# A change to a kernel

A Trainium2 kernel in raw Bass. Each change is traced through the code before it is run; then its result is given, and at the end why.

## The inputs

From the reference program:

~~~python
D_MODEL = 1024
BATCH = 1
SEQ = 512
DEPTH = 1
ROPE_THETA = 500000.0
EPS = 1e-6
Q_BLOCK = 128
NEG = -1e30
MLA_HEADS = 8
MLA_NOPE = 64
MLA_ROPE = 32
MLA_QK = MLA_NOPE + MLA_ROPE
MLA_V = 64
MLA_Q_LORA = 768
MLA_KV_LORA = 256
NSA_HEADS = 8
NSA_KV_GROUPS = 2
NSA_REP = NSA_HEADS // NSA_KV_GROUPS
NSA_HEAD = 64
NSA_ROT = NSA_HEAD // 4
CMP_LEN = 32
CMP_STRIDE = 16
CMP_HIDDEN = 256
SEL_LEN = 64
SEL_TOP = 8
SEL_Q_BLOCK = 64
WINDOW = 256
N_NSA_BRANCH = 3
FORCE_BONUS = 1e4
KV_W = NSA_KV_GROUPS * NSA_HEAD
N_BRANCH = 2
D_FF = -(-8 * D_MODEL // (3 * 256)) * 256
N_MOD = 6
IN_SIZES = (MLA_Q_LORA, MLA_KV_LORA, MLA_ROPE, NSA_HEADS * NSA_HEAD,
            KV_W, KV_W, KV_W, KV_W, KV_W, KV_W,
            NSA_HEADS * N_NSA_BRANCH, D_MODEL, D_MODEL)
D_IN = sum(IN_SIZES)
DEPTH_2 = 2
HEAD_DIM = 64
N_HEADS = D_MODEL // HEAD_DIM
N_HEADS_A = N_HEADS // 4
N_HEADS_B = N_HEADS // 4
N_HEADS_C = N_HEADS - N_HEADS_A - N_HEADS_B
WIDTH_A = N_HEADS_A * HEAD_DIM
def setup_inputs(seed=0):
    out = dict(first_inputs(seed))
    for name, value in second_inputs(seed + 1).items():
        if name != "x":
            out[name + "_2"] = value
    return out
def setup_inputs(seed=0):
    import zlib
    import numpy as np
    out = dict(_drawn_inputs(seed))
    spreads = {}
    factors = {'norm1_gain': 8.0,
     'mla_q_a_gain': 8.0,
     'mla_kv_a_gain': 8.0,
     'mla_q_gain': 8.0,
     'mla_k_gain': 8.0,
     'nsa_q_gain': 8.0,
     'nsa_kc_gain': 8.0,
     'nsa_ks_gain': 8.0,
     'nsa_kw_gain': 8.0,
     'cmp_pos_k': 8.0,
     'cmp_w1_k': 3.048,
     'cmp_w2_k': 3.172,
     'cmp_pos_v': 4.097,
     'norm2_gain': 7.092,
     'g_mix_2': 2.992,
     'lambda_k1_2': 4.108,
     'lambda_q2_2': 2.84,
     'g_diff_2': 42.848,
     'g_ffn_2': 7.945,
     'conv_b_2': 15.498,
     'g_final_2': 22.924}
    for name, (base, spread) in spreads.items():
        noise = np.random.default_rng([zlib.crc32(name.encode()), seed]).standard_normal(out[name].shape)
        drawn = base * np.exp(spread * noise) if base else spread * noise
        out[name] = __import__('jax').numpy.asarray(drawn.astype(out[name].dtype))
    for name, factor in factors.items():
        out[name] = (out[name] * factor).astype(out[name].dtype)
    return out
~~~

## The kernel

This version passes the check below. Parts that the changes do not touch are left out, as marked.

~~~python
import math
from contextlib import ExitStack
import numpy as np
import concourse.bass as bass
from concourse import mybir
D_MODEL, SEQ = 1024, 512
P = 128
KD = D_MODEL // P
TT = SEQ // P
LAYERS = 2
MLA_HEADS, MLA_NOPE, MLA_ROPE, MLA_V = 8, 64, 32, 64
MLA_QK = MLA_NOPE + MLA_ROPE
Q_LORA, KV_LORA = 768, 256
# ... lines 14 to 21 left out
D_FF = 2816
FB = D_FF // P
SLAB, PIECE = 2048, 512
# ... lines 25 to 27 left out
TAIL = 312
# ... lines 29 to 32 left out
N_IN, N_TAIL, N_QB, N_KVB, N_GATE, N_OM, N_ON, N_WOUT = 8, 2, 3, 1, 8, 2, 2, 4
N_UP, N_DOWN, N_IN2 = D_FF // 128, FB // 2, 12
# ... lines 35 to 38 left out
HALVED = N_UP - 4
OPERAND = {"M1": "A11", "M5": "S1", "M4": "A22", "M6": "S2", "M2": "A12", "M3": "S4", "M7": "S3"}
RING = 8
class Products:
    def __init__(self, n_slabs):
        self.order = []
        for n in range(n_slabs + 1):
            if n < n_slabs:
                self.order += [("M1", n), ("M5", n)]
            if n > 0:
                self.order.append(("M4", n - 1))
# ... lines 50 to 55 stand in the diff
            done += what != "M4"
            vec += OPERAND[what] in ("S1", "S4")
            pool += OPERAND[what] in ("A11", "S2", "A12", "S3")
            self.done.append(done)
            self.pool_low.append(pool)
            self.dve_low.append(vec)
PRODUCTS = Products(HALVED)
COLS = {}
for _name, _n in (("norm1", KD), ("norm2", KD), ("q_a", Q_LORA // P), ("kv_a", KV_LORA // P),
                  ("mix", LAYERS * KD), ("ffn", LAYERS * KD), ("final", KD), ("ada_b", N_ADA),
                  ("conv_w", LAYERS * 3 * 2 * FB), ("conv_b", LAYERS * 2 * FB)):
# ... lines 67 to 85 left out
def build(nc, xT_d, slabs_d, ada_d, c_d, cols_d, rows_d, consts_d, strips_d, pos_d, cpos_d,
# ... lines 87 to 91 left out
    with ctx:
# ... lines 93 to 97 left out
        raw = sb("raw", [P, 2, SLAB])
        w_hi = sb("w_hi", [P, 2, SLAB], f32r)
        w_lo = sb("w_lo", [P, 2, SLAB], f32r)
# ... lines 101 to 117 left out
        def at(name, offset, shape, dt=f32):
# ... lines 119 to 255 left out
        slab_loaded = [sem("slab_loaded0"), sem("slab_loaded1")]
        hi_done, slab_split, slab_used = sem("hi_done"), sem("slab_split"), sem("slab_used")
# ... lines 258 to 304 left out
        w_summed, op_hi, op_pool_low, op_dve_low = sem("w_summed"), sem("op_hi"), sem("op_pool_low"), sem("op_dve_low")
        op_used, snapped = sem("op_used"), sem("snapped")
        c11_taken, c12_taken, c21_taken, c22_taken = (sem("c11_taken"), sem("c12_taken"), sem("c21_taken"),
                                                      sem("c22_taken"))
        gates_silu, pair_done, b_hi_ready, b_low_ready = (sem("gates_silu"), sem("pair_done"), sem("b_hi_ready"),
                                                          sem("b_low_ready"))
        stored = sem("stored")
        UP0 = N_IN + N_TAIL + N_QB + N_KVB + N_GATE + N_OM + N_ON + N_WOUT
# ... lines 313 to 319 stand in the diff
            if name[0] == "S":
                return w_sums[int(name[1]) - 1]
            r, c = int(name[1]) - 1, int(name[2]) - 1
            return slab_blocks(n)[:, 4 * c:4 * c + 4, 128 * r:128 * r + 128]
        def slab_blocks(n):
            return raw[:, (HALVED0 + n) % 2, :].rearrange("p (k f) -> p k f", k=KD)
        def halves_of(n):
# ... lines 327 to 329 left out
        def _(sp):
# ... lines 331 to 333 left out
            def load_slab(slot, n):
                src = slabs_d[n] if isinstance(n, int) else slabs_d[ds(n, 1)].rearrange("o p f -> (o p) f")
                sp.dma_start(raw[:, slot, :], src).then_inc(slab_loaded[slot], 16)
            def load_ada(slot, n, home):
                sp.dma_start(home[:, slot, :], ada_d[n]).then_inc(ada_loaded[slot], 16)
# ... lines 339 to 360 left out
            def two_slabs(i):
                for s in (0, 1):
                    sp.wait_ge(slab_split, 2 * i + (s - 1))
                    load_slab(s, 2 * i + s)
            def some_ada(o, part, home, first=None, ks=range(KD)):
                for k in ks:
                    if o + k >= 2:
                        sp.wait_ge(ada_used, o + k - 1)
                    if first and k < 2:
                        sp.wait_ge(*first)
                    load_ada(k % 2, KD * part + k, home)
            for s in (0, 1):
                sp.wait_ge(slab_split, s + 1)
# ... lines 374 to 379 left out
            some_ada(0, 3, ada_late, first=(mla_q_ready, 1))
            some_ada(KD, 2, aux, first=(attended, 1), ks=range(4))
            gates2 = 2 * gates0 + 4
            for q in range(6):
                sp.wait_ge(slab_split, gates2 + q - 1)
# ... lines 385 to 390 left out
            for i in range(4):
                some_ada(3 * KD, 5, ada_last, first=(slab_used, up0 + N_UP), ks=(2 * i, 2 * i + 1))
# ... lines 393 to 396 left out
            sp.wait_ge(slab_split, N_SLABS - 2)
            load_slab(0, N_SLABS - 1)
            first = KD * (4 + LAYERS) + 4
            for k in range(0, KD, 2):
                sp.wait_ge(part_ready, first + k + 2)
                sp.dma_start(out_d[:, k:k + 2, :], t3[:, k:k + 2, :]).then_inc(stored, 16)
            sp.wait_ge(stored, 16 * KD // 2)
        @block.gpsimd
        def _(pool):
            nc.gpsimd.memset(zero_c[:], 0.0).then_inc(zero_ready, 1)
            pool.wait_ge(zero_ready, 1)
            zero = zero_c[:, 0:1].to_broadcast([P, SLAB])
# ... lines 409 to 420 stand in the diff
                    high = nc.gpsimd.tensor_tensor(w_hi[:, slot, c], raw[:, slot, c], zero[:, 0:c.stop - c.start], ALU.add)
                high.then_inc(hi_done, 1)
                pool.wait_ge(hi_done, n + (1 - own.skipped))
                for c in cuts:
                    low = nc.gpsimd.tensor_tensor(w_lo[:, slot, c], raw[:, slot, c], w_hi[:, slot, c].bitcast(f32),
                                                  ALU.subtract)
                low.then_inc(slab_split, 1)
            def halved_low():
                for j, (what, n) in enumerate(PRODUCTS.order):
                    name = OPERAND[what]
                    if name in ("S1", "S4"):
                        continue
                    if name == "A22":
                        pool.wait_ge(w_summed, 4 * n + 4)
# ... lines 435 to 441 stand in the diff
                def low(j):
                    pool.wait_ge(piece_hi, 4 * n + j + 1)
                    nc.gpsimd.tensor_tensor(w_lo[:, n, cuts[j]], raw[:, n, cuts[j]], w_hi[:, n, cuts[j]].bitcast(f32),
                                            ALU.subtract).then_inc(piece_split, 1)
                for j in range(4):
                    nc.gpsimd.tensor_tensor(w_hi[:, n, cuts[j]], raw[:, n, cuts[j]], zero[:, 0:PIECE], ALU.add
                                            ).then_inc(piece_hi, 1)
                    if j > 0:
                        low(j - 1)
                pool.drain().then_inc(hi_done, 1)
                low(3)
                pool.drain().then_inc(slab_split, 1)
# ... lines 454 to 458 left out
            def rotate(x, tmp, n):
# ... lines 460 to 470 left out
                nc.gpsimd.tensor_tensor(x1, a, b, ALU.subtract)
# ... lines 472 to 500 left out
            with pool.Fori(1, N_IN // 2) as i:
                for s in (0, 1):
                    split(s, 2 * i + s, i, piece=PIECE)
            for n in range(N_IN, 2 * n_pieces):
                split(n % 2, n, n // 2, piece=PIECE,
                      size=4 * TAIL if n < N_IN + N_TAIL else 2 * Q_LORA if n < N_IN + N_TAIL + N_QB else SLAB)
            for s in (0, 1):
                split(s, 2 * n_pieces + s, n_pieces)
            mla_heads()
            def run(n0, n1):
                if n0 % 2:
                    split(1, n0, n0 // 2)
                    n0 += 1
                with pool.Fori(n0 // 2, n1 // 2) as i:
                    for s in (0, 1):
                        split(s, 2 * i + s, i)
                if n1 % 2:
                    split(0, n1 - 1, n1 // 2)
            mlp0 = 2 * n_pieces + N_GATE + N_OM + N_ON + N_WOUT
            at = 2 * n_pieces + 2
            for n in [mlp0] + [mlp0 + N_UP + N_DOWN + layer * PER_LAYER + first for layer in range(LAYERS)
                               for first in (0, N_IN2 + N_WOUT)]:
                run(at, n)
                at = n + (4 if (n - mlp0 - N_UP - N_DOWN) % PER_LAYER == N_IN2 + N_WOUT else 2)
                for k in range(n, at):
                    split(k % 2, k, k // 2, piece=PIECE)
# ... lines 527 to 533 stand in the diff
            def __init__(self):
                self.meets = self.slab = self.drain = self.norms = self.bank = 0
                self.tile = self.value = self.map = self.pair = self.acopies = self.dcopies = 0
                self.turn = self.turn_a = self.turn_d = self.part = self.ffn = self.conv = 0
                self.x = self.free = self.pairs = self.roots = self.mixes = 0
        def meeting(name, eng, at_):
            def meet(n=1):
# ... lines 541 to 546 left out
        def slab_view(t, slot, k, n):
            return t[:, slot, 0:k * n].rearrange("p (k n) -> p k n", k=k)
        TURN_LAG, PAIR_LAG, COMBINE_LAG = 3, 5, 2
        S_BANKS, PT_BANKS, O_BANKS = 4, 2, 2
        M_SLOTS, P_SLOTS, PT_SLOTS, P_PAIRS = 2, 4, 3, 8
        FILL = (6, 1, 1, 1, 1)
        FILL_2 = (1, 1, 1, 1, 1, 1)
        class Plan:
            def __init__(self, jobs):
                self.scores, self.values, self.sums = [], [], []
                for m, jb in enumerate(jobs):
                    self.sums.append([sum(len(x["q"]) for x in jobs[:m]) + c for c in range(len(jb["q"]))])
                tiles, m = [], 0
                while m < len(jobs):
                    group = [m + 1, m] if m + 1 < len(jobs) and is_pair(jobs[m + 1]) else [m]
                    for j in (3, 0, 2, 1):
                        for g in group:
                            for c in range(len(jobs[g]["q"])):
                                self.scores.append((g, c, j, len(group) > 1))
                            tiles.append((g, j, len(self.scores) - 1))
# ... lines 567 to 575 left out
                value_of = {t[0:2]: v for v, t in enumerate(self.values)}
                at_job = [[v for v, t in enumerate(self.values) if t[0] == m] for m in range(len(jobs))]
                self.first, self.last = {vs[0] for vs in at_job}, {vs[-1] for vs in at_job}
                self.slots, self.before, last = [], [], {}
                self.masks, self.masked_before, last_mask = [], [], {}
                taken = {"pair": 0, "beside": 0, "alone": 0}
                for i, (m, c, j, woven) in enumerate(self.scores):
                    kind = "pair" if is_pair(jobs[m]) else "beside" if woven else "alone"
                    base, size = {"pair": (0, P_PAIRS), "beside": (P_PAIRS, 2), "alone": (0, P_SLOTS)}[kind]
                    slot = base + taken[kind] % size
                    taken[kind] += 1
                    self.slots.append(slot)
                    self.before.append(last.get(slot))
                    last[slot] = value_of[m, j]
                    slot = i % (M_SLOTS + 1 if woven else M_SLOTS)
# ... lines 591 to 707 left out
        def _(pe):
# ... lines 709 to 728 left out
            def mean_of_first(t):
                def after(b):
# ... lines 731 to 739 left out
            def slab_tokens(slot, hi, lo, k0, nk, n, banks, halves, start, stop, ready=None,
# ... lines 741 to 743 left out
                for k in range(nk):
# ... lines 745 to 754 left out
                    if k == nk - 1:
                        last.then_inc(slab_used, 1)
                    if between:
                        between(k)
            def chunk(bank0, ready=None, banks_ready=None, between=None, n=512):
                for s in (0, 1):
                    pe.wait_ge(slab_split, at_.slab + 1)
# ... lines 762 to 774 left out
            def input_tokens(hi, lo, n_chunks, t, inside):
# ... lines 776 to 786 left out
                def two(i, first, last=False):
                    for par in (0, 1):
# ... lines 789 to 792 left out
                        for s in (0, 1):
                            pe.wait_ge(slab_split, 4 * i + (at_.slab + 2 * par + s + 1))
                            slab_tokens((at_.slab + s) % 2, hi, lo, 4 * s, 4, 512, 4 * par, 1, s == 0, s == 1,
                                        ready if first and par == 0 else None,
                                        drained if first and s == par == 0 else None,
# ... lines 798 to 806 left out
            def slab_features(slot, nk, n, hi_k, lo_k, bank_of, start, stop, ready=None, bank_ready=None,
                              order=None, banks_signal=False, after=None, first_signal=None):
# ... lines 809 to 825 left out
                last.then_inc(slab_used, 1)
            def project(hi, lo, n, ready, bank_ready=None, after=None, by_bank=1, first=0):
                for s in range(first, n):
                    pe.wait_ge(slab_split, at_.slab + 1)
                    slab_features(at_.slab % 2, 2, 1024, lambda k: hi[:, 2 * s + k, :], lambda k: lo[:, 2 * s + k, :],
                                  lambda b: b, s == 0, s == n - 1, ready=lambda k: ready(2 * s + k),
                                  bank_ready=bank_ready if s == 0 else None, banks_signal=s == n - 1,
                                  order=range(KD) if s == n - 1 or s < by_bank - 1 else None,
                                  after=after if s == n - 1 else None)
                    at_.slab += 1
            def project_ffn(t, mean):
# ... lines 837 to 841 left out
                def one(slot, n, k0, start, stop):
                    pe.wait_ge(slab_split, n + 1)
# ... lines 844 to 847 left out
                    slab_features(slot, 2, 1024, lambda k: part(a_hi, k), lambda k: part(a_lo, k),
                                  lambda b: b, start, stop, bank_ready=bank_ready if start else None,
                                  order=(4, 5, 6, 7, 2, 0, 3, 1) if start else range(KD) if stop else None,
# ... lines 851 to 862 left out
            def project_halves(t):
                base, par = at_.slab, at_.slab % 2
                def bank_ready(b):
                    if b > 3:
                        pe.wait_ge(c11_taken, HALVED)
                    elif b > 1:
                        pe.wait_ge(c12_taken, HALVED if b == 2 + (HALVED - 1) % 2 else HALVED - 1)
                    else:
                        pe.wait_ge(c21_taken, HALVED if b == (HALVED - 1) % 2 else HALVED - 1)
                for s in range(N_DOWN):
                    pe.wait_ge(slab_split, base + s + 1)
                    if s == 0:
                        pe.wait_ge(b_low_ready, 2)
                    slab_features((par + s) % 2, 2, 1024, lambda k: b_hi[:, 2 * s + k, :], lambda k: b_lo[:, 2 * s + k, :],
# ... lines 877 to 879 left out
                                  order=(4, 6, 7, 5, 2, 3, 0, 1) if s == 0 else range(KD) if s == N_DOWN - 1 else None,
                                  banks_signal=s == N_DOWN - 1)
                at_.slab += N_DOWN
            def up_halves():
# ... lines 884 to 896 left out
                for j, (what, n) in enumerate(PRODUCTS.order):
                    if what == "M4":
                        pe.wait_ge(slab_split, HALVED0 + n + 1)
                        pe.wait_ge(c22_taken, n + 1)
                    elif what in ("M5", "M3"):
                        pe.wait_ge(op_dve_low, PRODUCTS.dve_low[j])
                    else:
                        pe.wait_ge(op_pool_low, PRODUCTS.pool_low[j])
                    if n == 0 and what in ("M5", "M6", "M7", "M4"):
                        pe.wait_ge(part_low, at_.part + {"M5": 1, "M6": 3, "M7": 2, "M4": 4}[what])
# ... lines 907 to 921 left out
                    if what in ("M6", "M3", "M7"):
                        pe.wait_ge(snapped, 3 * n + {"M6": 1, "M3": 2, "M7": 3}[what])
                    out = PS[:, 4 + n % 4 if what == "M2" else 2 + n % 2 if what in ("M5", "M3") else n % 2, 0:256]
                    wh, wl = ring_slot(w_hi, j), ring_slot(w_lo, j)
                    for k in range(4):
                        xh, xl = moving(what, k)
                        first = what in ("M1", "M5", "M2") and k == 0
# ... lines 929 to 931 left out
                    last.then_inc(slab_used if what == "M4" else op_used, 1)
                at_.part += 4
                at_.slab += N_UP
            def feature_slab_fill(slot, quarter, n, hi, lo, ready=None, first_signal=None, bank_ready=None):
                pe.wait_ge(slab_split, n + 1)
                slab_features(slot, 8, 256, lambda k: hi[:, k, :], lambda k: lo[:, k, :],
                              lambda b: 2 * quarter + b, True, True, ready=ready, bank_ready=bank_ready,
                              order=(0, 1) if first_signal and not ready else None, first_signal=first_signal)
# ... lines 940 to 1204 left out
            for s in range(N_QB):
                pe.wait_ge(slab_split, at_.slab + 1)
# ... lines 1207 to 1210 left out
            pe.wait_ge(slab_split, at_.slab + 1)
            wh, wl = slab_view(w_hi, at_.slab % 2, 2, 1024), slab_view(w_lo, at_.slab % 2, 2, 1024)
            for tt in range(TT):
# ... lines 1214 to 1225 left out
                last.then_inc(kv_done if tt < TT - 1 else slab_used, 1)
# ... lines 1227 to 1260 left out
            project(OnT_hi, OnT_lo, N_ON, lambda k: None,
                    lambda b: pe.wait_ge(bank_free, at_.free + b + 1))
            project(m_hi, m_lo, N_WOUT, part_waits(),
                    lambda b: pe.wait_ge(bank_free, at_.free + 8 + b + 1), mean_of_first(t3), by_bank=2)
# ... lines 1265 to 1275 left out
            for layer in range(LAYERS):
# ... lines 1277 to 1326 left out
                order = [i for _, i, _ in O2_TURNS] + [3]
# ... lines 1328 to 1340 left out
                pe.wait_ge(slab_split, at_.slab + 1)
                slab_features(at_.slab % 2, 2, 1024, lambda k: o_hi[:, k, :], lambda k: o_lo[:, k, :],
                              lambda b: b, True, False, ready=lambda k: pe.wait_ge(turned_dve, base + order.index(k) + 1),
                              bank_ready=o2_banks, order=(0, 1, 2, 4, 5, 6, 7, 3), after=last_turn)
                at_.slab += 1
                project(o_hi, o_lo, N_WOUT, lambda k: pe.wait_ge(turned_dve, base + order.index(k) + 1),
                        None, first=1)
# ... lines 1348 to 1351 left out
        def _(act):
# ... lines 1353 to 1370 left out
            def high_parts(t, hi, shift=None):
                for k in range(KD):
                    act.wait_ge(part_ready, at_.part + k + 1)
                    if shift is None:
                        A(hi[:, k, :], t[:, k, :], ACT.Copy).then_inc(part_hi, 1)
# ... lines 1376 to 1378 left out
            def gained(t, hi, gain):
                A(small[:, 8:9], eps_c, ACT.Sqrt)
                for k in range(KD):
                    act.wait_ge(x_ready, at_.x + k + 1)
                    A(PS[:, k, :] if k in (0, 2, 4) else t[:, k, :], xT[:, k, :], ACT.Square).then_inc(sq_ready, 1)
                    A(hi[:, k, :], xT[:, k, :], ACT.Copy, scale=gain[:, k:k + 1]).then_inc(gain_hi, 1)
# ... lines 1385 to 1393 left out
            def evacuate(dst, n_chunks):
                act.wait_ge(tok_inv, at_.mixes)
                with act.Fori(0, n_chunks // 2) as i:
                    for par in (0, 1):
                        act.wait_ge(slab_used, 4 * i + (at_.slab + 2 * par + 2))
                        evacuate_one(dst, 2 * i + par, 4 * par)
                if n_chunks % 2:
                    act.wait_ge(slab_used, at_.slab + 2 * n_chunks)
                    evacuate_one(dst, n_chunks - 1, 0)
                at_.slab += 2 * n_chunks
            def turn(items):
                for n, (_, w, acts, _) in enumerate(items):
                    if acts:
                        act.wait_ge(turned, at_.turn + n + 1)
                    for dst, scale in acts:
                        A(dst, PS[0:w, n % 8, :], ACT.Copy, scale=scale).then_inc(turned_act, 1)
                at_.turn += len(items)
            def turn_split_high(items, bank0=0):
                for n, (_, hi, lo, gain) in enumerate(items):
                    act.wait_ge(turned, at_.turn + n + 1)
                    A(hi, PS[:, (bank0 + n) % 8, :], ACT.Copy, scale=1.0 if gain is None else gain).then_inc(turned_act, 1)
# ... lines 1415 to 1417 left out
            def attend(jobs, ring, also=None, late=None):
# ... lines 1419 to 1421 left out
                for step in range(plan.steps):
                    if step < n:
# ... lines 1424 to 1426 left out
                        if plan.before[step] is not None:
                            act.wait_ge(probsT_ready, v0 + plan.before[step] + 1)
# ... lines 1429 to 1435 left out
                    for v in plan.turns.get(step, ()):
# ... lines 1437 to 1443 left out
                        A(turned_slot(ring, v, 128 * nb), PS[:, S_BANKS + v % PT_BANKS, 0:128 * nb],
                          ACT.Copy).then_inc(copied_act, 1)
# ... lines 1446 to 1463 left out
            for k in range(KD):
# ... lines 1465 to 1469 left out
                if k == 2:
                    A(inv_rms[:], PS[:, 4, :], ACT.Copy).then_inc(inv_kept, 1)
# ... lines 1472 to 1474 left out
            def take(c, bank0, n):
                act.wait_ge(slab_used, n)
                A(z[:, c, :, :], PS[:, bank0:bank0 + 4, :], ACT.Copy).then_inc(banks_drained, 1)
# ... lines 1478 to 1484 left out
            A(c_stage[:, :, :, 1, :], staged, ACT.Copy).then_inc(stage_ready, 1)
# ... lines 1486 to 1488 left out
            for n in (0, 2):
                act.wait_ge(cmp_turned, n + 1)
                A(c_kT[:, n, :], PS[:, n, :], ACT.Copy).then_inc(cmp_act, 1)
# ... lines 1492 to 1520 left out
            for n in (0, 2):
                act.wait_ge(nsa_turned, n + 1)
                for dst, scale in nsa_parts(n):
                    A(dst, PS[:, n, :], ACT.Copy, scale=scale).then_inc(nsa_act, 1)
            act.wait_ge(ck_turned, 1)
            A(c_kkT[:], PS[:, 0, 0:N_PAIR], ACT.Copy).then_inc(ckk_ready, 1)
# ... lines 1527 to 1548 left out
            for r in (0, 1):
                act.wait_ge(c_valued, r + 1)
                A(*take_compressed(r), ACT.Copy).then_inc(c_taken_act, 1)
            act.wait_ge(slab_used, N_IN + N_TAIL)
            A(z_tail[:], PS[:, 0:4, 0:TAIL], ACT.Copy).then_inc(banks_drained, 1)
# ... lines 1554 to 1560 left out
            act.wait_ge(slab_used, at_.slab)
# ... lines 1562 to 1568 left out
            def take_kv(tt):
                if tt < TT - 1:
                    act.wait_ge(kv_done, tt + 1)
                else:
                    act.wait_ge(slab_used, at_.slab + N_KVB)
# ... lines 1574 to 1576 left out
                A(kv_x[:, tt, :, MLA_QK:], src[:, :, MLA_NOPE:], ACT.Copy).then_inc(kv_taken, 1)
# ... lines 1578 to 1585 left out
            def mla_also(step):
# ... lines 1587 to 1597 left out
                if step - 1 in mla_step and mla_step[step - 1] % 2 == 0:
                    n = mla_step[step - 1]
                    act.wait_ge(mla_turned, n + 1)
                    A(mla_turns[n][1], PS[0:MLA_QK, 3, :], ACT.Copy, scale=q_gain[0:MLA_QK, :]).then_inc(mla_act, 1)
# ... lines 1602 to 1607 left out
            for q in range(N_GATE):
                act.wait_ge(slab_used, at_.slab + q + 1)
# ... lines 1610 to 1612 left out
            for k in range(KD):
                act.wait_ge(part_ready, at_.part + k + 1)
                A(m_hi[:, k, :], PS[:, k, :] if k < 2 else mrg[:, k, :], ACT.Copy).then_inc(part_hi, 1)
            at_.part += KD
            at_.slab += N_GATE + N_OM + N_ON + N_WOUT
            def early_parts(t, gain):
                A(small[:, 8:9], eps_c, ACT.Sqrt)
                for k in range(KD):
                    act.wait_ge(x_ready, at_.x + k + 1)
                    A(PS[:, k, :] if k in (0, 2, 4) else t[:, k, :], xT[:, k, :], ACT.Square).then_inc(sq_ready, 1)
                    A(u_hi[:, k, :], xT[:, k, :], ACT.Copy, scale=gain[:, k:k + 1]).then_inc(early_hi, 1)
# ... lines 1624 to 1629 left out
            def mlp_halves():
# ... lines 1631 to 1635 left out
                for n, i in enumerate((0, 2, 1, 3)):
                    act.wait_ge(part_ready, at_.part + n + 1)
                    A(xs_hi[i][:], x_sums[i][:], ACT.Copy).then_inc(part_hi, 1)
                at_.part += 4
                def plain(f):
                    half, b = divmod(f, 2)
                    if b == 0:
                        act.wait_ge(plain_first, 2 * half + 1)
                    else:
                        act.wait_ge(slab_used, at_.slab + 2 * half + 1)
                    if f > 0:
                        act.wait_ge(plain_done, f)
                    A(g_one[:], PS[:, 4 * half + b, :], ACT.Silu).then_inc(plain_silu, 1)
# ... lines 1649 to 1660 stand in the diff
                        act.wait_ge(slab_loaded[(HALVED0 + n) % 2], 16 * ((HALVED0 + n) // 2) + 16)
                    A(ring_slot(w_hi, j), operand(j), ACT.Copy).then_inc(op_hi, 1)
                def b_high(f):
                    if f < F_HALVED:
                        act.wait_ge(plain_done, f + 1)
                    else:
                        act.wait_ge(pair_done, HALVED // 2 if f > 15 else (f - F_HALVED) // 2 + 1)
                    A(b_hi[:, f, :], a_all[:, f, :], ACT.Copy).then_inc(b_hi_ready, 1)
                plain(0)
                plain(1)
                for j in range(4):
                    high(j)
                plain(2)
                plain(3)
                for j in range(4, RING):
                    high(j)
                for p, (what, n) in enumerate(PRODUCTS.order):
                    to = halves_of(n)
                    if what == "M4":
                        act.wait_ge(slab_used, HALVED0 + n + 1)
                        A(to[:, 1, 0:256], PS[:, n % 2, 0:256], ACT.Copy).then_inc(c21_taken, 1)
# ... lines 1682 to 1686 left out
                    if what == "M1":
                        if n % 2 == 0 and n >= 4:
                            act.wait_ge(pair_done, n // 2 - 1)
                        act.wait_ge(op_used, PRODUCTS.done[p])
                        A(to[:, 0, 0:256], PS[:, n % 2, 0:256], ACT.Copy).then_inc(snapped, 1)
                    if what == "M5":
                        act.wait_ge(op_used, PRODUCTS.done[p])
                        A(to[:, 1, 256:512], PS[:, 2 + n % 2, 0:256], ACT.Copy).then_inc(snapped, 1)
# ... lines 1695 to 1706 stand in the diff
                early_parts(t3, col("ffn", layer * KD, KD))
                fill0, f0 = at_.slab, at_.ffn
                def filled(i, half, b, slabs):
                    if b == 0:
                        act.wait_ge(up_first, 4 * i + (f0 + 2 * half + slabs))
                    else:
                        act.wait_ge(slab_used, 4 * i + (fill0 + 2 * half + slabs))
                def one(i, half, b, early=False):
# ... lines 1715 to 1721 left out
                    for t, bank, fb in ((tg, 4 * half + b, 0), (tv, 4 * half + 2 + b, FB)):
                        w = COLS["conv_w"][0] + (layer * 3 + 2) * 2 * FB + fb
                        c = COLS["conv_b"][0] + layer * 2 * FB + fb
# ... lines 1725 to 1730 left out
                    A(a_hi[:, fi, :], g.unsqueeze(1), ACT.Copy).then_inc(act_hi_ready, 1)
# ... lines 1732 to 1734 left out
                with act.Fori(1, FB // 4) as i:
# ... lines 1736 to 1738 left out
                for b in (0, 1):
                    one(FB // 4, 0, b)
                at_.slab += N_UP + N_DOWN
                at_.ffn += FB
                at_.conv += FB
            mlp_halves()
            act.dma_start(strip2[:], strips_d[1]).then_inc(strip_loaded, 16)
            for layer in range(LAYERS):
# ... lines 1747 to 1751 left out
                def two_taken(n):
# ... lines 1753 to 1755 left out
                    for dst, scale in acts:
                        A(dst, laid(PS[:, n % 4 if n < HEAD else 3, :], dst), ACT.Copy, scale=scale
# ... lines 1758 to 1761 left out
                act.wait_ge(slab_used, at_.slab)
# ... lines 1763 to 1767 left out
                def o2_high(n, i):
                    act.wait_ge(turned, at_.turn + n + 1)
                    A(o2_splits[i][1], PS[:, 3, :], ACT.Copy).then_inc(turned_act, 1)
# ... lines 1771 to 1791 left out
        def _(dve):
# ... lines 1793 to 1822 left out
            def banks(use):
                for b in range(8):
                    if b < 7:
                        dve.wait_ge(bank_done, at_.bank + b + 1)
                    else:
                        dve.wait_ge(slab_used, at_.slab)
# ... lines 1829 to 2178 left out
            dve.wait_ge(slab_used, N_IN + N_TAIL + N_QB)
# ... lines 2180 to 2225 left out
            def merged_low(k, total):
                dve.wait_ge(part_hi, at_.part + k + 1)
                V.tensor_tensor(m_lo[:, k, :], total, m_hi[:, k, :].bitcast(f32), ALU.subtract).then_inc(part_low, 1)
# ... lines 2229 to 2247 left out
            def mlp_halves():
# ... lines 2249 to 2252 left out
                V.tensor_tensor(x1[:], b12, b11, ALU.subtract).then_inc(part_ready, 1)
                then(V.tensor_tensor(x3[:], b22, b12, ALU.subtract).then_inc(part_ready, 1))
                then(V.tensor_tensor(x2[:], b22, x1[:], ALU.subtract).then_inc(part_ready, 1))
                V.tensor_tensor(x4[:], b21, x2[:], ALU.subtract).then_inc(part_ready, 1)
# ... lines 2257 to 2261 left out
                def plain(f):
# ... lines 2263 to 2265 left out
                    else:
                        dve.wait_ge(slab_used, at_.slab + 2 * half + 2)
                    dve.wait_ge(plain_silu, f + 1)
                    V.tensor_tensor(a_all[:, f, :], g_one[:], PS[:, 4 * half + 2 + b, :], ALU.mult).then_inc(plain_done, 1)
                def sums(n):
# ... lines 2271 to 2273 left out
                    dve.wait_ge(slab_loaded[(HALVED0 + n) % 2], 16 * ((HALVED0 + n) // 2) + 16)
                    dve.drain()
                    V.tensor_tensor(s1, a21, a22, ALU.add).then_inc(w_summed, 1)
                    if n > 0:
                        dve.wait_ge(op_pool_low, PRODUCTS.pool_low[PRODUCTS.at["M7", n - 1]])
                    then(V.tensor_tensor(s3, a11, a21, ALU.subtract).then_inc(w_summed, 1))
                    then(V.tensor_tensor(s2, s1, a11, ALU.subtract).then_inc(w_summed, 1))
                    V.tensor_tensor(s4, a12, s2, ALU.subtract).then_inc(w_summed, 1)
                def low(what, n):
                    j = PRODUCTS.at[what, n]
                    dve.wait_ge(op_hi, j + 1)
                    V.tensor_tensor(ring_slot(w_lo, j), operand(j), ring_slot(w_hi, j).bitcast(f32), ALU.subtract
                                    ).then_inc(op_dve_low, 1)
                def used(what, n):
                    dve.wait_ge(op_used, PRODUCTS.done[PRODUCTS.at[what, n]])
                def take_22(n):
                    used("M7", n)
# ... lines 2291 to 2298 left out
                def b_low(f):
                    dve.wait_ge(b_hi_ready, f + 1)
                    V.tensor_tensor(b_lo[:, f, :], a_all[:, f, :], b_hi[:, f, :].bitcast(f32), ALU.subtract
                                    ).then_inc(b_low_ready, 1)
# ... lines 2303 to 2305 left out
                low("M5", 0)
                plain(2)
                plain(3)
                low("M3", 0)
                for n in range(HALVED):
                    if n > 0:
                        take_22(n - 1)
                    if n + 1 < HALVED:
                        sums(n + 1)
                        low("M5", n + 1)
                    if n > 0 and n % 2 == 0:
                        multiply(n // 2 - 1)
                    used("M2", n)
                    to = halves_of(n)[:, 0, :]
# ... lines 2320 to 2330 stand in the diff
                    b_low(f)
                at_.slab += N_UP
                modulate_more(3 * KD, 5, ada_last, aux[:, 0, :])
                then(V.tensor_tensor(gt2, gt2, col("ada_b", 5 * KD, KD), ALU.add))
                residual(N_DOWN, t4, gt2, col("mix", 0, KD))
            def mlp(layer):
                norm(t3, f_hi, f_lo, col("ffn", layer * KD, KD))
                f0 = at_.ffn
                def one(i, half, b):
# ... lines 2340 to 2344 left out
                    for tap in (1, 0):
                        for t, bank, fb in ((tg, 4 * half + b, 0), (tv, 4 * half + 2 + b, FB)):
                            w = COLS["conv_w"][0] + (layer * 3 + tap) * 2 * FB + fb
# ... lines 2348 to 2358 left out
                    V.tensor_tensor(a_lo[:, ds(f, 1), :], g.unsqueeze(1), a_hi[:, ds(f, 1), :].bitcast(f32), ALU.subtract
                                    ).then_inc(act_low_ready, 1)
                for b in (0, 1):
                    if b == 0:
                        dve.wait_ge(up_first, f0 + 2)
                    else:
                        dve.wait_ge(slab_used, at_.slab + 2)
# ... lines 2366 to 2371 left out
                with dve.Fori(1, FB // 4) as i:
# ... lines 2373 to 2375 left out
                for b in (0, 1):
                    one(FB // 4, 0, b)
                at_.slab += N_UP
                at_.ffn += FB
                at_.conv += FB
# ... lines 2381 to 2384 left out
            for layer in range(LAYERS):
# ... lines 2386 to 2421 left out
                dve.wait_ge(slab_used, at_.slab)
# ... lines 2423 to 2469 left out
def host_arrays(a):
# ... lines 2471 to 2483 left out
    first = np.concatenate([qn, kc, vc, ks, vs, cq, ckv], 1)
# ... lines 2485 to 2540 left out
~~~

## The check

Each version is built for the chip and then run in the instruction-level simulator with its race detector on. The run must end, and the outputs must be finite and agree with the reference within bounds. A version can fail by a data race, a semaphore race, a deadlock, NaN or inf, wrong values, a read of memory that it has not written, or a refusal by the build. The simulator fills memory that was never written with NaN and refuses most reads of bytes that still belong to an earlier tile.

## Change 1, to the kernel above

~~~diff
--- before.py
+++ after.py
@@ -50,6 +50,14 @@
             if n < n_slabs:
                 self.order += [("M6", n), ("M2", n), ("M3", n), ("M7", n)]
         self.at = {p: j for j, p in enumerate(self.order)}
+        total = len(self.order)
+        self.slot = [j % RING for j in range(total - 4)] + [4, 5, 6, 7]
+        self.before, held = [], {}
+        for j, slot in enumerate(self.slot):
+            self.before.append(held.get(slot))
+            held[slot] = j
+        self.after = {before: j for j, before in enumerate(self.before) if before is not None}
+        self.free = [max(held[0], held[1]), max(held[2], held[3])]
         self.done, self.pool_low, self.dve_low = [], [], []
         done = pool = vec = 0
         for what, _ in self.order:
@@ -313,7 +321,8 @@
         HALVED0 = UP0 + N_UP - HALVED
         F_HALVED = N_UP - HALVED
         def ring_slot(t, j):
-            return t[:, j % RING // 4, 512 * (j % 4):512 * (j % 4) + 512].rearrange("p (k f) -> p k f", k=4)
+            slot = PRODUCTS.slot[j]
+            return t[:, slot // 4, 512 * (slot % 4):512 * (slot % 4) + 512].rearrange("p (k f) -> p k f", k=4)
         def operand(j):
             what, n = PRODUCTS.order[j]
             name = OPERAND[what]
@@ -409,12 +418,9 @@
             class Own:
                 skipped = 0
             own = Own()
-            def split(slot, n, nth, halved_done=None, piece=SLAB, size=SLAB):
+            def split(slot, n, nth, first=False, piece=SLAB, size=SLAB):
                 pool.wait_ge(slab_loaded[slot], 16 * nth + 16)
-                if halved_done:
-                    pool.wait_ge(op_used, halved_done)
-                    pool.wait_ge(slab_used, n - 1)
-                else:
+                if not first:
                     pool.wait_ge(slab_used, n - 1)
                 cuts = [slice(a, min(a + piece, size)) for a in range(0, size, piece)]
                 for c in cuts:
@@ -435,7 +441,7 @@
                     pool.wait_ge(op_hi, j + 1)
                     nc.gpsimd.tensor_tensor(ring_slot(w_lo, j), operand(j), ring_slot(w_hi, j).bitcast(f32), ALU.subtract
                                             ).then_inc(slab_split if name == "A22" else op_pool_low, 1)
-                own.skipped += HALVED
+                own.skipped += HALVED + 1
             def split_first(n):
                 pool.wait_ge(slab_loaded[n], 16)
                 cuts = [slice(a, a + PIECE) for a in range(0, SLAB, PIECE)]
@@ -527,7 +533,14 @@
                 if n == mlp0:
                     halved_low()
                     at = HALVED0 + HALVED
-                    split(0, at, at // 2, PRODUCTS.done[PRODUCTS.at["M7", HALVED - 1]])
+                    pool.wait_ge(op_hi, len(PRODUCTS.order) + 2)
+                    for u in (0, 1):
+                        cut = slice(512 * u, 512 * u + 512)
+                        if u:
+                            pool.wait_ge(op_dve_low, PRODUCTS.dve_low[-1] + 1)
+                        low = nc.gpsimd.tensor_tensor(w_lo[:, 0, cut], raw[:, 0, cut], w_hi[:, 0, cut].bitcast(f32),
+                                                      ALU.subtract)
+                    low.then_inc(slab_split, 1)
                     at += 1
             run(at, N_SLABS)
         class Place:
@@ -1649,12 +1662,13 @@
                 def high(j):
                     what, n = PRODUCTS.order[j]
                     name = OPERAND[what]
-                    if j < RING:
+                    before = PRODUCTS.before[j]
+                    if before is None:
                         act.wait_ge(slab_used, HALVED0 - 1 + j // 4)
-                    elif PRODUCTS.order[j - RING][0] == "M4":
-                        act.wait_ge(slab_used, HALVED0 + PRODUCTS.order[j - RING][1] + 1)
+                    elif PRODUCTS.order[before][0] == "M4":
+                        act.wait_ge(slab_used, HALVED0 + PRODUCTS.order[before][1] + 1)
                     else:
-                        act.wait_ge(op_used, PRODUCTS.done[j - RING])
+                        act.wait_ge(op_used, PRODUCTS.done[before])
                     if name[0] == "S":
                         act.wait_ge(w_summed, 4 * n + {"S1": 1, "S3": 2, "S2": 3, "S4": 4}[name])
                     else:
@@ -1695,12 +1709,19 @@
                     if what == "M6":
                         act.wait_ge(op_used, PRODUCTS.done[p])
                         A(to[:, 0, 256:512], PS[:, n % 2, 0:256], ACT.Copy).then_inc(snapped, 1)
-                        if n == HALVED - 1:
-                            for f in range(8):
-                                b_high(f)
-                    if p + RING < len(PRODUCTS.order):
-                        high(p + RING)
-                for f in range(8, FB):
+                    if p in PRODUCTS.after:
+                        high(PRODUCTS.after[p])
+                    if what == "M5" and n == HALVED - 1:
+                        b_high(0)
+                        b_high(1)
+                    if p == PRODUCTS.free[0]:
+                        act.wait_ge(slab_loaded[0], 16 * ((HALVED0 + HALVED) // 2) + 16)
+                        act.wait_ge(slab_used, HALVED0 + HALVED - 1)
+                        for u in (1, 0):
+                            act.wait_ge(op_used, PRODUCTS.done[PRODUCTS.free[u]])
+                            A(w_hi[:, 0, 1024 * u:1024 * u + 1024], raw[:, 0, 1024 * u:1024 * u + 1024], ACT.Copy
+                              ).then_inc(op_hi, 1)
+                for f in range(2, FB):
                     b_high(f)
                 at_.slab += N_UP + N_DOWN
             def mlp(layer):
@@ -2320,11 +2341,17 @@
                     V.tensor_tensor(to[:, 0:256], PS[:, 4 + n % 4, 0:256], to[:, 0:256], ALU.add).then_inc(c11_taken, 1)
                     if n + 1 < HALVED:
                         low("M3", n + 1)
+                    else:
+                        b_low(0)
+                        b_low(1)
                     used("M3", n)
                     dve.wait_ge(snapped, 3 * n + 3)
                     V.tensor_tensor(to[:, 256:512], PS[:, 2 + n % 2, 0:256], to[:, 256:512], ALU.add).then_inc(c12_taken, 1)
+                dve.wait_ge(op_hi, len(PRODUCTS.order) + 1)
+                V.tensor_tensor(w_lo[:, 0, 1024:2048], raw[:, 0, 1024:2048], w_hi[:, 0, 1024:2048].bitcast(f32),
+                                ALU.subtract).then_inc(op_dve_low, 1)
                 take_22(HALVED - 1)
-                for f in range(8):
+                for f in range(2, 8):
                     b_low(f)
                 multiply(HALVED // 2 - 1)
                 for f in range(8, FB):
~~~

### Trace

1. Hunks in order.
- `Products`: adds `slot`, `before`, `after`, `free`.
- `ring_slot`: indexes `w_hi`/`w_lo` by the new slot.
- `split`: loses `halved_done` and gains `first`.
- `halved_low`: adds `HALVED + 1` to `own.skipped`.
- Pool block at `mlp0`: the split of the first down slab becomes two subtracts into `w_lo[:, 0, 0:1024]`, waiting on `op_hi` and `op_dve_low`.
- `high`: WAR waits keyed on `before`.
- ScalarE loop: `b_high(0)` and `b_high(1)` move after the last M5, two copies fill `w_hi[:, 0]`, and the other `b_high` calls follow the loop.
- VectorE: `b_low(0)` and `b_low(1)` move earlier, and a subtract is added into `w_lo[:, 0, 1024:2048]`.

2. Numbers. N_UP is 22 and HALVED is 18. UP0 = 8+2+3+1+8+2+2+4 = 30, so HALVED0 = 34, and the new slab is 52, slot 0. The order has 6 + 17·7 + 1 = 126 entries. For n = 16: M1 111, M5 112, M4(15) 113, M6 114, M2 115, M3 116, M7 117. For n = 17: 118, 119, M4(16) 120, 121, 122, 123, 124. M4(17) is 125.

3. Slots. Entries 0 to 121 keep j % 8, and 122 to 125 take 4, 5, 6, 7, so the list has 126 entries. `before` of 122 to 125 is 116 to 119, none an M4. Final holders of slots 0 to 3 are 120, 121, 114, 115, so `free` is [121, 115]. Entries 114 and 115 are absent from `after`.

4. Does `op_hi >= j + 1` still count correctly? Trips: p = 0 issues 8, p = 60 issues 68, p = 113 issues 121, 114 and 115 issue none, 116 to 119 issue 122 to 125. The issue order stays ascending, and one engine makes every increment. The two new copies come at p = 121 and bring 127 and 128. The counts hold.

5. Can the later highs lock the ring? VectorE at n = 16 runs `low("M3", 17)`, needing `op_hi` 124, issued at p = 117 after `op_used` reaches `done[117]`, M7(16). PE's M3(16) needs VectorE's earlier `low("M3", 16)`. M7(16) needs `snapped` 51, posted at p = 114, and a pool low whose high was issued at p = 109. Neither printed wait needs VectorE past its current place. High 123 needs `w_summed` 72, already made by `sums(17)`. M4(16) then needs `c22_taken` 17, from `take_22(16)` immediately after. No cycle appears in these lines; PE lines 907 to 921 are unprinted.

6. Does the copy into `w_hi[:, 0]` overwrite live operands? For u = 1 it covers slots 2 and 3, last used by 114 and 115; the code waits for `PRODUCTS.done[PRODUCTS.free[1]]`. For u = 0 it covers 120 and 121. `done[121]` covers M6(17), and `act.wait_ge(slab_used, HALVED0 + HALVED - 1)`, value 51, covers M4(16). The Trainium skill's TensorE page states that MATMULs complete in program order, so those signals cover earlier reads too. Low readers of the high halves preceded the PE use. Ordered.

7. Is slab 52 present and is raw slot 0 free? ScalarE waits `slab_loaded[0]` for 16·26+16 = 432, the 27th even slab. By the printed loader pattern, slab 52 may load once `slab_split` is 51, which pool posts at entry 120. The A11, A12 and A22 highs and lows of n = 16 precede that, and its A22 wait includes `w_summed` 68. The replacement in slot 0, slab 54, needs `slab_split` 53, which comes after all three new raw readers.

8. Could that new load wait close a cycle? VectorE now waits `op_hi` 127 before `take_22(17)`, which feeds `c22_taken` 18, M4(17) and `slab_used` 52. The SP queue has `first=(slab_used, up0 + N_UP)`, apparently 52, on the last ada loads. If the load of slab 52 were queued behind that wait, nothing would move. SP lines 385 to 390 and 393 to 396 decide it and are not printed. The usual two-slab prefetch places it ahead, but no printed line proves it. It remains an open risk.

9. Low half. VectorE writes slots 2 and 3 of `w_lo` after `op_hi` 127, hence after 114 and 115. Pool writes 0:512 and 512:1024 after 128, hence after 120 and 121. The three regions are disjoint and cover 2048 columns. `op_dve_low` ends at 36 from the loop, and pool waits for 37, so the VectorE part is finished before `low.then_inc(slab_split, 1)`. Each pool core does its share of the two subtracts in order, so the last increment covers both. ScalarE's u = 1 increment cannot stand for u = 0, since pool waits 128.

10. Counts after. `slab_split` is 34 + 18 + 1 = 53, matching `base + s + 1` for base 52. `hi_done` is 34; split(53) raises it to 35 and waits for 53 + 1 − 19 = 35. That split also waits `slab_used` 52, so entries 122 to 125 in slots 4 to 7 are finished. The removed waits on `op_used` and `slab_used` are replaced by ScalarE's.

11. Remaining waits at the end. VectorE's `b_low(0)` and `b_low(1)` need `b_hi_ready` 2, issued after M5(17). `plain_done` for f = 0 and 1 is long past. `b_low(2)` onward follows `take_22(17)`, while ScalarE reaches those highs after M4(17), which `take_22(17)` releases. No circle. PE's `b_low_ready` 2 is met.

12. Do the early `b_hi` and `b_lo` writes hit live operands? `b_high(0)` was ordered after M6(17) and is now only after M5(17). `b_low(0)` was after M7(17) and is now after M2(17). If those rows overlay a moving operand of M6, M3, M7 or M4, that is a race. The buffer placement is unprinted. Only two of eight rows were moved, and nothing printed shows an overlap.

13. Operand legality. ScalarE copies raw into f32r as `high` does. VectorE and pool subtract SBUF tensors with equal starting partitions and shapes, with no PSUM operand on pool. The `first` default of `split` suits every printed call.

14. Weighing. The slot map, counts and half ordering all close. The riskiest new access is the copy into `w_hi[:, 0]`, closed by `act.wait_ge(op_used, PRODUCTS.done[PRODUCTS.free[u]])` with the `slab_used` 51 wait. Two doubts rest on unprinted lines: the overlay of rows 0 and 1, and the place of slab 52 on the SP queue. A pass is the forecast.

Verdict before the run: it passes the check (chance of passing: 71 in 100).

### Result

The version passed the check. It also gave the right result on a Trainium2 chip.

## Why change 1 passed

A near version deadlocked:

~~~text
DeadlockException: Deadlock detected!
simulate(): machine quiescent with 10 timeline(s) still parked — deadlock:
  Core 0: PL waits for ACT, ACT waits for SP, SP waits for PL.
  The program has branches, so an instruction said to be still to come may never run.
  Core 0: PL is stuck at I-805 (TensorTensor, kernel.py:442): op_hi (Sem242) is 120 and must be >= 121. ACT I-13082 (Activation, kernel.py:1671) would add 1, but comes 3 instructions after I-13078, where ACT is stuck; 5 more instructions would add to it.
[cut]
~~~

From that version to this one (the hunks that bear on the fault; 3 others are left out):

~~~diff
--- before.py
+++ after.py
@@ -52,5 +52,5 @@
         self.at = {p: j for j, p in enumerate(self.order)}
         total = len(self.order)
-        self.slot = [j % RING for j in range(total - 6)] + [4 + (total + j) % 4 for j in range(-6, 0)]
+        self.slot = [j % RING for j in range(total - 4)] + [4, 5, 6, 7]
         self.before, held = [], {}
         for j, slot in enumerate(self.slot):
@@ -58,5 +58,5 @@
             held[slot] = j
         self.after = {before: j for j, before in enumerate(self.before) if before is not None}
-        self.low_half_free = max(held[slot] for slot in range(4))
+        self.free = [max(held[0], held[1]), max(held[2], held[3])]
         self.done, self.pool_low, self.dve_low = [], [], []
         done = pool = vec = 0
@@ -1705,15 +1710,17 @@
                         act.wait_ge(op_used, PRODUCTS.done[p])
                         A(to[:, 0, 256:512], PS[:, n % 2, 0:256], ACT.Copy).then_inc(snapped, 1)
-                        if n == HALVED - 1:
-                            for f in range(8):
-                                b_high(f)
                     if p in PRODUCTS.after:
                         high(PRODUCTS.after[p])
-                    if p == PRODUCTS.low_half_free:
+                    if what == "M5" and n == HALVED - 1:
+                        b_high(0)
+                        b_high(1)
+                    if p == PRODUCTS.free[0]:
                         act.wait_ge(slab_loaded[0], 16 * ((HALVED0 + HALVED) // 2) + 16)
-                        act.wait_ge(slab_used, HALVED0 + HALVED - 2)
-                        act.wait_ge(op_used, PRODUCTS.done[p])
-                        A(w_hi[:, 0, :], raw[:, 0, :], ACT.Copy).then_inc(hi_done, 1)
-                for f in range(8, FB):
+                        act.wait_ge(slab_used, HALVED0 + HALVED - 1)
+                        for u in (1, 0):
+                            act.wait_ge(op_used, PRODUCTS.done[PRODUCTS.free[u]])
+                            A(w_hi[:, 0, 1024 * u:1024 * u + 1024], raw[:, 0, 1024 * u:1024 * u + 1024], ACT.Copy
+                              ).then_inc(op_hi, 1)
+                for f in range(2, FB):
                     b_high(f)
                 at_.slab += N_UP + N_DOWN
~~~

The most fragile place is ScalarE's wait for slab 52, `act.wait_ge(slab_loaded[0], 16 * ((HALVED0 + HALVED) // 2) + 16)`, value 432. By the printed loader pattern that load needs `slab_split` 51, which Pool posts with the low of entry 120, M4(16), and that low needs `op_hi` 121. So ScalarE must issue high 120 before it blocks.

It does. `self.slot` keeps entries 0 to 121 at `j % RING`, so entry 120 follows 112, and its high is issued at p = 112. `free[0]` is 121, so the wait comes at p = 121, when all 126 highs have been issued.

The near version gave its last six entries slots 4, 5, 6, 7, 4, 5. Entry 120 then followed 116, and `low_half_free` was 115. ScalarE blocked at p = 115 with 120 highs issued; high 120 was due at p = 116. The message shows Pool at `op_hi` 120 needing 121, five further increments behind the missing one, and the cycle Pool, ACT, SP, Pool. It does not print the semaphores of the ACT and SP waits; `slab_loaded` and `slab_split` are the likely ones.

The rule shows in the message, which places the missing increment after the instruction where ACT is stuck: each engine runs its waits in program order.

The trace in hindsight. The forecast was right. Steps 4 and 7 hold the deciding facts: highs are issued through 125 by p = 119, the copies come at p = 121, and slab 52 loads after Pool's entry 120. Step 8 asked whether the load wait closes a cycle, but looked only at VectorE's wait and the SP queue and never set high 120 against that wait, so the risk the near version shows was not closed explicitly.



Steps 8 and 12 rested on left-out lines: the order of SP's loads, and the placement of the rows written by `b_high` and `b_low`. Step 5 also left part of PE unseen. The pass shows that SP's order does not deadlock and that the simulator's race detector found no conflict with the two moved rows.

To carry over. When an in-order engine gains a wait for a load into a reused buffer, trace what frees that buffer back to its producers, and check that every instruction of the waiting engine on that path is issued before the wait. A new slot map can move those instructions past it.
